# A change to a kernel

A Trainium2 kernel in Tile. Each change is traced through the code before it is run; then its result is given, and at the end why.

## The inputs

From the reference program:

~~~python
D_MODEL = 1024
BATCH = 1
SEQ = 512
DEPTH = 1
A_GROUPS = 4
A_GROUP_DIM = 128
A_WIDTH = A_GROUPS * A_GROUP_DIM
CHUNK = 128
N_HEADS = 4
HEAD_DIM = 128
B_WIDTH = N_HEADS * HEAD_DIM
KV_LATENT = 256
ROT_DIM = HEAD_DIM // 4
IDX_HEADS = 4
IDX_DIM = 64
IDX_ROT = IDX_DIM // 4
TOPK_MAX = 256
Q_BLOCK = 128
ROPE_THETA = 500000.0
N_BRANCHES = 2
PEER_HEADS = 8
PEER_KEY_DIM = 256
PEER_HALF = PEER_KEY_DIM // 2
N_KEYS = 128
N_EXPERTS = N_KEYS * N_KEYS
PEER_TOPK = 16
PEER_BLOCK = 128
EPS = 1e-6
SPLITS = (A_WIDTH, A_WIDTH, B_WIDTH, KV_LATENT, IDX_HEADS * IDX_DIM, IDX_DIM, IDX_HEADS, N_BRANCHES * D_MODEL)
IN_WIDTH = sum(SPLITS)
SPLIT_OFFSETS = tuple(int(o) for o in np.cumsum(SPLITS)[:-1])
kernel_name = "hybrid_gmlp_dsa_peer_block"
_drawn_inputs = setup_inputs
def setup_inputs(seed: int = 0) -> dict:
    key = jax.random.key(seed)
    ks = jax.random.split(key, 24)
    f32 = jnp.float32
    L = DEPTH
    nrm = lambda k, shape, scale: jax.random.normal(k, shape, f32) * scale
    x = jax.random.normal(ks[0], (BATCH, SEQ, D_MODEL), f32)
    positions = jnp.broadcast_to(jnp.arange(SEQ, dtype=jnp.int32)[None, :], (BATCH, SEQ))
    return {
        "x": x,
        "positions": positions,
        "norm1_g": 1.0 + nrm(ks[1], (L, D_MODEL), 0.02),
        "w_in": nrm(ks[2], (L, D_MODEL, IN_WIDTH), D_MODEL ** -0.5),
        "v_norm_g": 1.0 + nrm(ks[3], (L, A_WIDTH), 0.02),
        "v_norm_b": nrm(ks[4], (L, A_WIDTH), 0.02),
        "spatial_w": nrm(ks[5], (L, A_GROUPS, CHUNK, CHUNK), CHUNK ** -0.5),
        "spatial_b": 1.0 + nrm(ks[6], (L, A_GROUPS, CHUNK), 0.1),
        "kv_norm_g": 1.0 + nrm(ks[7], (L, KV_LATENT), 0.02),
        "w_uk": nrm(ks[8], (L, KV_LATENT, HEAD_DIM), KV_LATENT ** -0.5),
        "w_uv": nrm(ks[9], (L, KV_LATENT, HEAD_DIM), KV_LATENT ** -0.5),
        "q_norm_g": 1.0 + nrm(ks[10], (L, HEAD_DIM), 0.02),
        "k_norm_g": 1.0 + nrm(ks[11], (L, HEAD_DIM), 0.02),
        "w_a_out": nrm(ks[12], (L, A_WIDTH, D_MODEL), A_WIDTH ** -0.5),
        "w_b_out": nrm(ks[13], (L, B_WIDTH, D_MODEL), B_WIDTH ** -0.5),
        "w_o": nrm(ks[14], (L, D_MODEL, D_MODEL), D_MODEL ** -0.5),
        "norm2_g": 1.0 + nrm(ks[15], (L, D_MODEL), 0.02),
        "peer_wq": nrm(ks[16], (L, D_MODEL, PEER_HEADS * PEER_KEY_DIM), D_MODEL ** -0.5),
        "peer_subkeys": nrm(ks[17], (L, PEER_HEADS, 2, N_KEYS, PEER_HALF), PEER_HALF ** -0.5),
        "peer_u": nrm(ks[18], (L, N_EXPERTS, D_MODEL), D_MODEL ** -0.5),
        "peer_v": nrm(ks[19], (L, N_EXPERTS, D_MODEL), 0.5 * PEER_HEADS ** -0.5),
    }
def setup_inputs(seed=0):
    import zlib
    import numpy as np
    out = dict(_drawn_inputs(seed))
    spreads = {}
    factors = {'norm1_g': 3.218,
     'v_norm_g': 27.969,
     'v_norm_b': 28.559,
     'kv_norm_g': 8.0,
     'q_norm_g': 8.0,
     'k_norm_g': 8.0,
     'norm2_g': 36.952,
     'spatial_b': 3.542}
    for name, (base, spread) in spreads.items():
        noise = np.random.default_rng([zlib.crc32(name.encode()), seed]).standard_normal(out[name].shape)
        drawn = base * np.exp(spread * noise) if base else spread * noise
        out[name] = __import__('jax').numpy.asarray(drawn.astype(out[name].dtype))
    for name, factor in factors.items():
        out[name] = (out[name] * factor).astype(out[name].dtype)
    return out
~~~

## The kernel

This version passes the check below. Parts that the changes do not touch are left out, as marked.

~~~python
import math
from contextlib import ExitStack
import concourse.bass as bass
import concourse.tile as tile
from concourse import mybir
from concourse.masks import make_identity
from concourse._compat import with_exitstack
F32 = mybir.dt.float32
F32R = mybir.dt.float32r
F16 = mybir.dt.float16
I32 = mybir.dt.int32
U32 = mybir.dt.uint32
AF = mybir.ActivationFunctionType
ALU = mybir.AluOpType
AX = mybir.AxisListType
PSUM = bass.MemoryType.PSUM
DRAM = bass.MemoryType.DRAM
P = 128
S = 512
D = 1024
NB = S // P
KC = D // P
# ... lines 23 to 27 left out
PH = 8
PK = 16
# ... lines 30 to 49 left out
def kernel_body(ctx: ExitStack, tc: tile.TileContext, x, pos, cst, wtok, wsm, wcol, wkv, spt,
                             wab, wo, wq, skt, g2b, u_rows, ut, v_rows, out, dbg=None):
    nc = tc.nc
    V, G, A, T, SY = nc.vector, nc.gpsimd, nc.scalar, nc.tensor, nc.sync
    const = ctx.enter_context(tc.tile_pool(name="const", bufs=1))
    wp = ctx.enter_context(tc.tile_pool(name="wp", bufs=3))
    ident = const.tile([P, P], F32, name="ident")
    make_identity(nc, ident)
    cs = const.tile([P, NCST], F32, name="cs")
    SY.dma_start(cs, cst)
# ... lines 60 to 72 stand in the diff
        T.matmul(ps, lh, rl, start=False, stop=False)
        T.matmul(ps, ll, rh, start=False, stop=stop)
    def rstd(pool, ss, n, shape, name):
        v = pool.tile(shape, F32, name=name + "v", tag="rs_v%d" % shape[-1])
        r = pool.tile(shape, F32, name=name + "r", tag="rs_r%d" % shape[-1])
        t = pool.tile(shape, F32, name=name + "t", tag="rs_t%d" % shape[-1])
        V.tensor_scalar(v, ss, 1.0 / n, EPS, ALU.mult, ALU.add)
        A.activation(t, v, AF.Sqrt)
        V.reciprocal(r, t)
        V.tensor_tensor(t, r, r, ALU.mult)
        V.tensor_tensor(t, t, v, ALU.mult)
        V.tensor_scalar(t, t, -0.5, 1.5, ALU.mult, ALU.add)
        V.tensor_tensor(r, r, t, ALU.mult)
        return r
    def norm_transpose(pool, psp, hi, lo, gain, rows):
        ss = pool.tile([P, NB], F32, name="ss")
        for b in range(NB):
            sq = pool.tile([P, D], F32, name="sq", bufs=1)
            A.activation(sq, rows(b), AF.Square, accum_out=ss[:, b:b + 1])
        r = rstd(pool, ss, D, [P, NB], "n")
        xs = []
        for b in range(NB):
            t = pool.tile([P, D], F32, name="xs", bufs=NB)
            A.activation(t, rows(b), AF.Copy, scale=r[:, b:b + 1])
            xs.append(t)
        for k in range(KC):
            ps = psp.tile([P, S], F32, name="ps_tr", tag="mm")
            for b in range(NB):
                T.transpose(ps[:, b * P:(b + 1) * P], xs[b][:, k * P:(k + 1) * P], ident)
            g = gain[:, k:k + 1]
            A.activation(hi[:, k, :], ps, AF.Copy, scale=g)
# ... lines 104 to 110 stand in the diff
        ry = c1.enter_context(tc.tile_pool(name="ry", bufs=1, side="right"))
        sgp = c1.enter_context(tc.tile_pool(name="sgp", bufs=10, side="right"))
        yah = ry.tile([P, 4, S], F32R, name="yah")
        yal = ry.tile([P, 4, S], F32R, name="yal")
        ybh = ry.tile([P, 4, S], F32R, name="ybh")
        ybl = ry.tile([P, 4, S], F32R, name="ybl")
        xh = tpool.tile([P, KC, S], F32R, name="xh", tag="th")
        xl = tpool.tile([P, KC, S], F32R, name="xl", tag="tl")
        cos = const.tile([P, NB, 16], F32, name="cos")
        sin = const.tile([P, NB, 16], F32, name="sin")
        with tc.tile_pool(name="rp", bufs=1) as rp:
# ... lines 122 to 149 left out
            a0 = sub_mul(rem, a1, 2.0 ** 9)
# ... lines 151 to 172 left out
        with tc.tile_pool(name="xin", bufs=1, reuse_waits="tile") as xp:
# ... lines 174 to 178 left out
        pp = att.enter_context(tc.tile_pool(name="pp", bufs=1, reuse_waits="tile"))
        sc = att.enter_context(tc.tile_pool(name="sc", bufs=2, reuse_waits="tile"))
        spw = pp.tile([P, 4, P], F32, name="spw")
        SY.dma_start(spw, spt)
        G.affine_select(spw, spw, pattern=[[0, 4], [1, P]], compare_op=ALU.is_ge, fill=0.0, base=0,
                        channel_multiplier=-1)
        wkvs = pp.tile([P, 2, 256], F32, name="wkvs")
        SY.dma_start(wkvs, wkv)
        def tok_group(g):
            ps = [mm.tile([P, S], F32, name=f"pt{g}_{b}", tag="mm") for b in range(NB)]
            for kp in range(4):
                hi, lo = load_w(wtok[g * 4 + kp])
                for kk in range(2):
                    k = 2 * kp + kk
                    for b in range(NB):
                        bs = slice(b * P, (b + 1) * P)
                        mm3(ps[b], xh[:, k, bs], xl[:, k, bs], hi[:, kk * 512:(kk + 1) * 512],
                            lo[:, kk * 512:(kk + 1) * 512], k == 0, k == KC - 1)
            return ps
        ps = tok_group(2)
        ck = [sc.tile([P, S], F32, name=f"ck{b}", tag="tk", bufs=10) for b in range(NB)]
# ... lines 200 to 206 stand in the diff
        A.copy(smh[:, :KC * NS], smr[:, :KC * NS])
        G.tensor_tensor(sml[:, :KC * NS], smr[:, :KC * NS], smh[:, :KC * NS].bitcast(F32), ALU.subtract)
        kiw = [pp.tile([P, NS], F32, name=f"kiw{b}") for b in range(NB)]
        for b in range(NB):
            pk = sm.tile([P, S], F32, name="pk", tag="sm")
            bs = slice(b * P, (b + 1) * P)
            for k in range(KC):
                ks = slice(k * NS, (k + 1) * NS)
                mm3(pk[:, :NS], xh[:, k, bs], xl[:, k, bs], smh[:, ks], sml[:, ks], k == 0, k == KC - 1)
            A.copy(kiw[b], pk[:, :NS])
        def rope(t, b, nh, w, half):
# ... lines 218 to 220 left out
            cc = cos[:, b, ::st].unsqueeze(1).to_broadcast([P, nh, half])
# ... lines 222 to 238 left out
        for b in range(1, NB):
            pq = sm.tile([P, S], F32, name="pq", tag="sm")
            for h in range(IH):
                T.transpose(pq[:ID, h * P:(h + 1) * P], ck[b][:, 256 + h * ID:256 + (h + 1) * ID], ident)
            A.copy(qit[b], pq[:ID, :].rearrange("p (h t) -> p h t", h=IH))
        madd = []
        for b in range(NB):
            n = (b + 1) * P
            m = pp.tile([P, n], F32, name=f"madd{b}")
            madd.append(m)
            if b == 0:
                G.memset(m, 0.0)
# ... lines 251 to 261 stand in the diff
                    V.tensor_scalar(s, rl, w, None, ALU.mult)
                else:
                    V.scalar_tensor_tensor(s, rl, w, s, ALU.mult, ALU.add)
            dg = s[:, b * P:n]
            G.affine_select(dg, dg, pattern=[[-1, P]], compare_op=ALU.is_ge, fill=FILL, base=0, channel_multiplier=1)
            for r in range(16):
                m8 = sc.tile([P, 8], F32, name="m8", tag="m8")
                V.max(m8, s)
                V.match_replace(s, m8, s, MARK)
# ... lines 271 to 277 stand in the diff
            A.activation(sq, ck[b][:, :256], AF.Square, accum_out=ss[:, b:b + 1])
        rc = rstd(sc, ss, LAT, [P, NB], "c")
        for b in range(NB):
            V.scalar_tensor_tensor(ck[b][:, :256], ck[b][:, :256], rc[:, b:b + 1], c("kvg"), ALU.mult, ALU.mult)
        for k in range(2):
            pc = sm.tile([P, S], F32, name="pc", tag="sm")
            for b in range(NB):
                T.transpose(pc[:, b * P:(b + 1) * P], ck[b][:, k * P:(k + 1) * P], ident)
            A.copy(cnT[k], pc)
        kk_ = []
        ss = sc.tile([P, NB], F32, name="ss_k", tag="ss1")
        for b in range(NB):
# ... lines 290 to 295 left out
            sq = sc.tile([P, 256], F32, name="sqc", tag="sqc")
            A.activation(sq[:, :P], kb, AF.Square, accum_out=ss[:, b:b + 1])
            kk_.append(kb)
        rk = rstd(sc, ss, HD, [P, NB], "k")
        pkt = sm.tile([P, S], F32, name="pkt2", tag="sm")
        for b in range(NB):
            V.scalar_tensor_tensor(kk_[b], kk_[b], rk[:, b:b + 1], c("kg"), ALU.mult, ALU.mult)
            rope(kk_[b], b, 1, HD, 16)
            T.transpose(pkt[:, b * P:(b + 1) * P], kk_[b], ident)
        A.copy(kT, pkt)
        ps = tok_group(1)
        qT = []
        qs = [sc.tile([P, S], F32, name=f"qs{b}", tag="tk", bufs=10) for b in range(NB)]
# ... lines 309 to 315 stand in the diff
        for b in range(NB):
            for h in range(NH):
                qv = qs[b][:, h * HD:(h + 1) * HD]
                V.scalar_tensor_tensor(qv, qv, rq[:, b * NH + h:b * NH + h + 1], c("qg"), ALU.mult, ALU.mult)
            rope(qs[b], b, NH, HD, 16)
            pq = sm.tile([P, S], F32, name="pq2", tag="sm")
            for h in range(NH):
                T.transpose(pq[:, h * P:(h + 1) * P], qs[b][:, h * HD:(h + 1) * HD], ident)
            qT.append(sc.tile([P, S], F32, name=f"qT{b}", tag="tk", bufs=10))
            A.copy(qT[b], pq)
        ps = tok_group(0)
        vs = [sc.tile([P, S], F32, name=f"vs{b}", tag="tk", bufs=10) for b in range(NB)]
# ... lines 328 to 336 left out
        for b in range(NB):
            V.tensor_scalar(vs[b], vs[b], mv[:, b, 0:1], rv[:, b:b + 1], ALU.subtract, ALU.mult)
            G.tensor_tensor(vs[b], vs[b], c("vg"), ALU.mult)
            G.tensor_tensor(vs[b], vs[b], c("vb"), ALU.add)
        def col_tile(i):
            hi, lo = load_w(wcol[i])
            ps = mm.tile([P, S], F32, name=f"pcol{i}", tag="mm")
            for k in range(KC):
                ks = slice(k * P, (k + 1) * P)
                mm3(ps, hi[:, ks], lo[:, ks], xh[:, k, :], xl[:, k, :], k == 0, k == KC - 1)
            return ps
        def put_split(hi, lo, src):
            A.copy(hi, src)
# ... lines 350 to 362 stand in the diff
        def attend(b):
            n = (b + 1) * P
            ph = []
# ... lines 366 to 377 stand in the diff
                ph.append(pr)
            pts = []
            for k in range(b + 1):
# ... lines 381 to 387 stand in the diff
            for k in range(b + 1):
                T.matmul(py, vv[:, k, :], pts[k], start=k == 0, stop=k == b)
            bs = slice(b * P, (b + 1) * P)
            pyv = py.rearrange("p (h t) -> p h t", h=NH)
            A.copy(ybh[:, :, bs], pyv)
            V.tensor_tensor(ybl[:, :, bs], pyv, ybh[:, :, bs].bitcast(F32), ALU.subtract)
        sg = {}
        def gate_tile(i):
            ps = col_tile(4 + i)
            t = (sgp if len(sg) < 10 else sgq).tile([P, S], F32, name=f"sg{i}", tag="sg")
            A.activation(t, ps, AF.Sigmoid)
            sg[i] = t
        for b in range(NB):
            attend(b)
        for i in range(5):
            gate_tile(i)
# ... lines 404 to 410 stand in the diff
            gate_tile(8 + i)
        mh = tpool.tile([P, KC, S], F32R, name="mh", tag="th")
        ml = tpool.tile([P, KC, S], F32R, name="ml", tag="tl")
        for i in range(8):
            hi, lo = load_w(wab[i])
            pa = mm.tile([P, S], F32, name="pwa", tag="mm")
            pb = mm.tile([P, S], F32, name="pwb", tag="mm")
            for g in range(4):
                ks = slice(g * P, (g + 1) * P)
                mm3(pa, hi[:, ks], lo[:, ks], yah[:, g, :], yal[:, g, :], g == 0, g == 3)
            for g in range(4):
                ks = slice((4 + g) * P, (5 + g) * P)
                mm3(pb, hi[:, ks], lo[:, ks], ybh[:, g, :], ybl[:, g, :], g == 0, g == 3)
            t1 = sc.tile([P, S], F32, name="mt1")
            t2 = sc.tile([P, S], F32, name="mt2")
            V.tensor_tensor(t1, pa, sg[i], ALU.mult)
            V.tensor_tensor(t2, pb, sg[8 + i], ALU.mult)
# ... lines 428 to 434 stand in the diff
                hi, lo = load_w(wo[hf * 4 + kp])
                for kk in range(2):
                    k = 2 * kp + kk
                    for b in range(NB):
                        bs = slice(b * P, (b + 1) * P)
# ... lines 440 to 626 stand in the diff
            V.tensor_tensor(pl, pr, ph.bitcast(F32), ALU.subtract)
            for b in range(NB - 1):
                bs = slice(b * P, (b + 1) * P)
# ... lines 630 to 643 stand in the diff
    for k in f:
        if k not in ("x", "positions"):
            f[k] = f[k][0]
    w_in = f["w_in"]
    def tok(w):
        return w.reshape(4, 2, P, 512).transpose(0, 2, 1, 3).reshape(4, P, D)
    def col(w):
        n = w.shape[1] // P
        return w.reshape(KC, P, n, P).transpose(2, 1, 0, 3).reshape(n, P, D)
# ... lines 653 to 677 left out
_NAMES = ["x", "pos", "cst", "wtok", "wsm", "wcol", "wkv", "spt", "wab", "wo", "wq", "skt", "g2b", "u_rows", "ut", "v_rows"]
def kernel(**inputs):
# ... lines 680 to 683 left out
    laid = _layout(inputs)
    arrays, args = {}, []
    for name in _NAMES:
        a = laid[name]
# ... lines 688 to 694 stand in the diff
~~~

## The check

Each version is built for the chip and then run in the instruction-level simulator with its race detector on. The run must end, and the outputs must be finite and agree with the reference within bounds. A version can fail by a data race, a semaphore race, a deadlock, NaN or inf, wrong values, a read of memory that it has not written, or a refusal by the build. The simulator fills memory that was never written with NaN and refuses most reads of bytes that still belong to an earlier tile. Tile gives a tile its slot at its first write; tiles of one tag take their slots in the order in which the code first writes them, while other ready work may be reordered; a deadlock over slots is found when the kernel is built.

## Change 1, to the kernel above

~~~diff
--- before.py
+++ after.py
@@ -60,13 +60,17 @@
     def c(n):
         a, b = CO[n]
         return cs[:, a:b]
-    def load_w(src, lo_eng=None):
-        raw = wp.tile([P, D], F32, name="wraw", tag="wraw", bufs=2)
+    last_lo = [None]
+    RAW = 4
+    def load_w(src, lo_eng=None, wp=wp, raws=RAW):
+        raw = wp.tile([P, D], F32, name="wraw", tag="wraw", bufs=raws)
         hi = wp.tile([P, D], F32R, name="whi", tag="whi")
         lo = wp.tile([P, D], F32R, name="wlo", tag="wlo")
         SY.dma_start(raw, src)
         A.copy(hi, raw)
-        (lo_eng or G).tensor_tensor(lo, raw, hi.bitcast(F32), ALU.subtract)
+        ins = (lo_eng or G).tensor_tensor(lo, raw, hi.bitcast(F32), ALU.subtract)
+        if lo_eng is None:
+            last_lo[0] = ins
         return hi, lo
     def mm3(ps, lh, ll, rh, rl, start, stop):
         T.matmul(ps, lh, rh, start=start, stop=False)
@@ -104,7 +108,6 @@
             V.scalar_tensor_tensor(lo[:, k, :], ps, g, hi[:, k, :].bitcast(F32), ALU.mult, ALU.subtract)
         return xs
     tpool = ctx.enter_context(tc.tile_pool(name="tpool", bufs=1))
-    h2 = None
     with ExitStack() as c1:
         mm = c1.enter_context(tc.tile_pool(name="mm", bufs=6, space=PSUM))
         sm = c1.enter_context(tc.tile_pool(name="sm", bufs=2, space=PSUM))
@@ -200,7 +203,7 @@
         for b in range(NB):
             (A.copy if b % 2 else V.tensor_copy)(ck[b], ps[b])
         NS = 68
-        smr = wp.tile([P, D], F32, name="wraw", tag="wraw", bufs=2)
+        smr = wp.tile([P, D], F32, name="wraw", tag="wraw", bufs=RAW)
         smh = wp.tile([P, D], F32R, name="whi", tag="whi")
         sml = wp.tile([P, D], F32R, name="wlo", tag="wlo")
         SY.dma_start(smr[:, :KC * NS], wsm)
@@ -251,11 +254,11 @@
                 G.affine_select(m, m, pattern=[[-1, P]], compare_op=ALU.is_ge, fill=NEG, base=0,
                                 channel_multiplier=1)
                 continue
-            s = sc.tile([P, S], F32, name="score", tag="w", bufs=14)[:, :n]
+            s = sc.tile([P, S], F32, name="score", tag="w", bufs=12)[:, :n]
             for h in range(IH):
                 pl = sm.tile([P, S], F32, name="pl", tag="sm")
                 T.matmul(pl[:, :n], qit[b][:, h, :], kit[:, :n], start=True, stop=True)
-                rl = sc.tile([P, S], F32, name="rl", tag="w", bufs=14)[:, :n]
+                rl = sc.tile([P, S], F32, name="rl", tag="w", bufs=12)[:, :n]
                 A.activation(rl, pl[:, :n], AF.Relu, scale=ID ** -0.5 * IH ** -0.5)
                 w = kiw[b][:, ID + h:ID + h + 1]
                 if h == 0:
@@ -271,7 +274,7 @@
             V.tensor_scalar(m, s, MARK, NEG, ALU.not_equal, ALU.mult)
         kT = pp.tile([P, S], F32, name="kT")
         vv = pp.tile([P, NB, P], F32, name="vv")
-        cnT = [sc.tile([P, S], F32, name=f"cnT{k}", tag="w", bufs=14) for k in range(2)]
+        cnT = [sc.tile([P, S], F32, name=f"cnT{k}", tag="w", bufs=12) for k in range(2)]
         ss = sc.tile([P, NB], F32, name="ss_ckv", tag="ss1")
         for b in range(NB):
             sq = sc.tile([P, 256], F32, name="sqc", tag="sqc")
@@ -309,7 +312,7 @@
         ssq = sc.tile([P, NB * NH], F32, name="ss_q", tag="ss16")
         for b in range(NB):
             (A.copy if b % 2 else V.tensor_copy)(qs[b], ps[b])
-            sq = sc.tile([P, S], F32, name="sqq", tag="w", bufs=14)
+            sq = sc.tile([P, S], F32, name="sqq", tag="w", bufs=12)
             G.tensor_tensor(sq, qs[b], qs[b], ALU.mult)
             V.tensor_reduce(ssq[:, b * NH:(b + 1) * NH], sq.rearrange("p (h w) -> p h w", h=NH), AX.X, ALU.add)
         rq = rstd(sc, ssq, HD, [P, NB * NH], "q")
@@ -350,13 +353,13 @@
             V.tensor_tensor(lo, src, hi.bitcast(F32), ALU.subtract)
         for g in range(4):
             ps = col_tile(g)
-            ug = sc.tile([P, S], F32, name="ug", tag="w", bufs=14)
+            ug = sc.tile([P, S], F32, name="ug", tag="w", bufs=12)
             A.activation(ug, ps, AF.Gelu_apprx_tanh)
             pz = sm.tile([P, S], F32, name="pz", tag="sm")
             for b in range(NB):
                 T.matmul(pz[:, b * P:(b + 1) * P], vs[b][:, g * P:(g + 1) * P], spw[:, g, :], start=True, stop=True)
             sbg = c("sb")[:, g * P:(g + 1) * P].unsqueeze(1).to_broadcast([P, NB, P])
-            t = sc.tile([P, S], F32, name="zt", tag="w", bufs=14)
+            t = sc.tile([P, S], F32, name="zt", tag="w", bufs=12)
             V.tensor_tensor(t.rearrange("p (b t) -> p b t", b=NB), pz.rearrange("p (b t) -> p b t", b=NB), sbg, ALU.add)
             V.tensor_tensor(t, t, ug, ALU.mult)
             put_split(yah[:, g, :], yal[:, g, :], t)
@@ -366,12 +369,12 @@
             for h in range(NH):
                 pa = sm.tile([P, S], F32, name="pa", tag="sm")
                 T.matmul(pa[:, :n], qT[b][:, h * P:(h + 1) * P], kT[:, :n], start=True, stop=True)
-                t = sc.tile([P, S], F32, name="at", tag="w", bufs=14)[:, :n]
+                t = sc.tile([P, S], F32, name="at", tag="w", bufs=12)[:, :n]
                 mx = sc.tile([P, 4], F32, name="mx", tag="mx", bufs=4)
                 V.tensor_tensor_reduce(out=t, in0=pa[:, :n], in1=madd[b], scale=1.0, scalar=FILL, op0=ALU.add,
                                        op1=ALU.max, accum_out=mx[:, 0:1])
                 V.tensor_scalar(mx[:, 1:2], mx[:, 0:1], -ATT_SCALE, None, ALU.mult)
-                pr = sc.tile([P, S], F32, name="pr", tag="w", bufs=14)[:, :n]
+                pr = sc.tile([P, S], F32, name="pr", tag="w", bufs=12)[:, :n]
                 A.activation(pr, t, AF.Exp, bias=mx[:, 1:2], scale=ATT_SCALE, accum_out=mx[:, 2:3])
                 V.reciprocal(mx[:, 3:4], mx[:, 2:3])
                 V.tensor_scalar(pr, pr, mx[:, 3:4], None, ALU.mult)
@@ -381,7 +384,7 @@
                 pt = sm.tile([P, S], F32, name="ptr", tag="sm")
                 for h in range(NH):
                     T.transpose(pt[:, h * P:(h + 1) * P], ph[h][:, k * P:(k + 1) * P], ident)
-                pT = sc.tile([P, S], F32, name="pT", tag="w", bufs=14)
+                pT = sc.tile([P, S], F32, name="pT", tag="w", bufs=12)
                 (A.copy if k % 2 else V.tensor_copy)(pT, pt)
                 pts.append(pT)
             py = sm.tile([P, S], F32, name="py", tag="sm")
@@ -404,7 +407,10 @@
             gate_tile(8 + i)
         att.close()
         sgq = c1.enter_context(tc.tile_pool(name="sgq", bufs=6, side="right"))
-        h2 = ctx.enter_context(tc.tile_pool(name="h2p", bufs=1)).tile([P, NB, D], F32, name="h2")
+        h2l = ctx.enter_context(tc.tile_pool(name="h2l", bufs=1)).tile([P, D], F32, name="h2l")
+        h2c = ExitStack()
+        h2d = h2c.enter_context(tc.tile_pool(name="h2d", bufs=1)).tile([P, NB - 1, D], F32, name="h2d")
+        h2 = [h2d[:, b, :] for b in range(NB - 1)] + [h2l]
         sc = c1.enter_context(tc.tile_pool(name="sc2", bufs=3, side="right"))
         for i in range(5, 8):
             gate_tile(i)
@@ -428,7 +434,7 @@
             G.tensor_tensor(t1, t1, t2, ALU.add)
             put_split(mh[:, i, :], ml[:, i, :], t1)
         for b in range(NB):
-            SY.dma_start(h2[:, b, :], x[b * P:(b + 1) * P, :])
+            SY.dma_start(h2[b], x[b * P:(b + 1) * P, :])
         for hf in range(2):
             ps = [mm.tile([P, S], F32, name=f"po{hf}_{b}", tag="mm") for b in range(NB)]
             for kp in range(4):
@@ -440,187 +446,255 @@
                         mm3(ps[b], mh[:, k, bs], ml[:, k, bs], hi[:, kk * 512:(kk + 1) * 512],
                             lo[:, kk * 512:(kk + 1) * 512], k == 0, k == KC - 1)
             for b in range(NB):
-                hv = h2[:, b, hf * 512:(hf + 1) * 512]
+                hv = h2[b][:, hf * 512:(hf + 1) * 512]
                 V.tensor_tensor(hv, hv, ps[b], ALU.add)
     if dbg == 1:
         for b in range(NB):
             SY.dma_start(out[b * P:(b + 1) * P, :], h2[:, b, :])
         return
     ND = S - P
-    TC = 32
+    TC = 16
+    TO = 8
     NCH = ND // TC
+    JG = 8
+    AHEAD = 80
+    KEPT = 24
+    EARLY = 2
     GS = 2.0 ** 15
     dram = ctx.enter_context(tc.tile_pool(name="dram", bufs=1, space=DRAM))
     gd = dram.tile([P, NCH, P, TC], F32, name="gd")
-    ad = dram.tile([P, P, ND], F32, name="ad")
-    spp = ctx.enter_context(tc.tile_pool(name="spp", bufs=1))
+    hd = dram.tile([P, NB - 1, D], F32, name="hd")
+    psa = ctx.enter_context(tc.tile_pool(name="psa", bufs=2, space=PSUM))
+    hh = tpool.tile([P, KC, S], F32R, name="hh", tag="th")
+    hl = tpool.tile([P, KC, S], F32R, name="hl", tag="tl")
+    spp = ctx.enter_context(tc.tile_pool(name="spp", bufs=1, side="right"))
     hn3 = spp.tile([P, D], F32, name="hn3")
     dots = spp.tile([P, P], F32, name="dots")
     coef = spp.tile([P, P], F32, name="coef")
     gate3 = spp.tile([P, P], F32, name="gate3")
     eid = spp.tile([P, P], I32, name="eid")
-    gat = ctx.enter_context(tc.tile_pool(name="gat", bufs=3))
-    hh = tpool.tile([P, KC, S], F32R, name="hh", tag="th")
-    hl = tpool.tile([P, KC, S], F32R, name="hl", tag="tl")
-    with ExitStack() as c2:
-        mm = c2.enter_context(tc.tile_pool(name="mm2", bufs=3, space=PSUM))
-        sm = c2.enter_context(tc.tile_pool(name="sm2", bufs=2, space=PSUM))
-        gp = c2.enter_context(tc.tile_pool(name="gp", bufs=3, space=PSUM))
+    gat = ctx.enter_context(tc.tile_pool(name="gat", bufs=3, side="right"))
+    with tc.tile_pool(name="pst", bufs=3, space=PSUM) as pst:
+        SY.dma_start(hd, h2d)
         with tc.tile_pool(name="xin2", bufs=1, reuse_waits="tile") as xp:
             g2t = xp.tile([P, D], F32, name="g2t")
             SY.dma_start(g2t, g2b)
-            xs = norm_transpose(xp, mm, hh, hl, c("g2"), lambda b: h2[:, b, :])
+            xs = norm_transpose(xp, pst, hh, hl, c("g2"), lambda b: h2[b])
             G.tensor_tensor(hn3, xs[NB - 1], g2t, ALU.mult)
+    h2c.close()
+    ad = dram.tile([AHEAD - KEPT, P, ND], F32, name="ad")
+    spill = ctx.enter_context(tc.tile_pool(name="spill", bufs=2, reuse_waits="tile"))
+    stash = ctx.enter_context(tc.tile_pool(name="stash", bufs=KEPT + 1, reuse_waits="tile"))
+    def expert_in(j):
+        hi, lo = load_w(ut[j])
+        ps = psa.tile([P, S], F32, name="pa", tag="pa")
+        for k in range(KC):
+            kk = slice(k * P, (k + 1) * P)
+            mm3(ps[:, :ND], hi[:, kk], lo[:, kk], hh[:, k, :ND], hl[:, k, :ND], k == 0, k == KC - 1)
+        if KEPT <= j < AHEAD:
+            a = spill.tile([P, ND], F32, name="actd")
+            A.activation(a, ps[:, :ND], AF.Gelu_apprx_tanh)
+            SY.dma_start(ad[j - KEPT], a)
+            return None
+        a = stash.tile([P, ND], F32, name="act")
+        A.activation(a, ps[:, :ND], AF.Gelu_apprx_tanh)
+        return a
+    def gather(table, s):
+        t = gat.tile([P, D], F32, name="gt", tag="gt")
+        with tc.issue_after(last_lo[0].ins):
+            G.indirect_dma_start(out=t, out_offset=None, in_=table,
+                                 in_offset=bass.IndirectOffsetOnAxis(ap=eid[:, s:s + 1], axis=0))
+        return t
+    def sparse_in(s):
+        t = gather(u_rows, s)
+        V.tensor_tensor_reduce(out=t, in0=t, in1=hn3, scale=1.0, scalar=0.0, op0=ALU.mult, op1=ALU.add,
+                               accum_out=dots[:, s:s + 1])
+        if s % PK == PK - 1:
+            hs = slice(s - PK + 1, s + 1)
+            A.activation(coef[:, hs], dots[:, hs], AF.Gelu_apprx_tanh)
+            V.tensor_tensor(coef[:, hs], coef[:, hs], gate3[:, hs], ALU.mult)
+    def sparse_out(s):
+        t = gather(v_rows, s)
+        V.scalar_tensor_tensor(h2l, t, coef[:, s:s + 1], h2l, ALU.mult, ALU.add)
+    acts = []
+    n_in = 0
+    def ahead(n, sparse=True):
+        nonlocal n_in
+        for _ in range(min(n, AHEAD - len(acts))):
+            acts.append(expert_in(len(acts)))
+            if sparse and len(acts) % EARLY == 0:
+                sparse_in(n_in)
+                n_in += 1
+    with ExitStack() as c2:
+        sm = c2.enter_context(tc.tile_pool(name="sm2", bufs=3, space=PSUM))
+        gp = c2.enter_context(tc.tile_pool(name="gp", bufs=3, space=PSUM))
         kp = c2.enter_context(tc.tile_pool(name="kp", bufs=1, reuse_waits="tile"))
-        ks = c2.enter_context(tc.tile_pool(name="ks", bufs=2, reuse_waits="tile"))
-        oh = c2.enter_context(tc.tile_pool(name="oh", bufs=6, reuse_waits="tile"))
-        chp = c2.enter_context(tc.tile_pool(name="chp", bufs=2, reuse_waits="tile"))
-        sk = kp.tile([P, 16, P], F32, name="sk")
-        SY.dma_start(sk, skt)
         iota_i = kp.tile([P, P], I32, name="iota_i")
         G.iota(iota_i, pattern=[[1, P]], base=0, channel_multiplier=0)
         iota = kp.tile([P, P], F16, name="iota")
         V.tensor_copy(iota, iota_i)
-        it16 = kp.tile([P, PK], F32, name="it16")
-        V.tensor_copy(it16, iota_i[:, :PK])
+        it16 = iota[:, :PK]
+        iob = kp.tile([P, TO, P], F16, name="iob")
+        V.tensor_copy(iob, iota.unsqueeze(1).to_broadcast([P, TO, P]))
         order = [NB - 1] + list(range(NB - 1))
         top_s = [kp.tile([P, PH, 2, PK], F32, name=f"top_s{b}") for b in range(NB)]
         top_i = [kp.tile([P, PH, 2, PK], U32, name=f"top_i{b}") for b in range(NB)]
-        best = [kp.tile([P, PH, PK], F32, name=f"best{b}") for b in range(NB)]
-        bpos = [kp.tile([P, PH, PK], U32, name=f"bpos{b}") for b in range(NB)]
         def top16(vals, idx, src):
             V.max(vals[:, :8], src)
             V.max_index(idx[:, :8], vals[:, :8], src)
             V.match_replace(src, vals[:, :8], src, MARK)
             V.max(vals[:, 8:], src)
             V.max_index(idx[:, 8:], vals[:, 8:], src)
-        for h in range(PH):
-            subs = []
-            for p in range(2):
-                hp = 2 * h + p
-                hi, lo = load_w(wq[hp])
-                ps = mm.tile([P, S], F32, name="pq", tag="mm")
-                for k in range(KC):
-                    kk = slice(k * P, (k + 1) * P)
-                    mm3(ps, hi[:, kk], lo[:, kk], hh[:, k, :], hl[:, k, :], k == 0, k == KC - 1)
-                qt = ks.tile([P, S], F32, name="qt")
-                A.copy(qt, ps)
-                pu = sm.tile([P, S], F32, name="psub", tag="sm")
-                for b in range(NB):
-                    T.matmul(pu[:, b * P:(b + 1) * P], qt[:, b * P:(b + 1) * P], sk[:, hp, :], start=True, stop=True)
-                sub = ks.tile([P, S], F32, name="sub", bufs=4)
-                A.copy(sub, pu)
-                subs.append(sub)
-            for b in order:
+        with tc.tile_pool(name="kq", bufs=2, reuse_waits="tile") as kq:
+            sk = kq.tile([P, 16, P], F32, name="sk", bufs=1)
+            SY.dma_start(sk, skt)
+            for h in range(PH):
+                subs = []
                 for p in range(2):
-                    top16(top_s[b][:, h, p, :], top_i[b][:, h, p, :], subs[p][:, b * P:(b + 1) * P])
-                cand = ks.tile([P, PK, PK], F32, name="cand")
-                V.tensor_tensor(cand, top_s[b][:, h, 0, :].unsqueeze(2).to_broadcast([P, PK, PK]),
-                                top_s[b][:, h, 1, :].unsqueeze(1).to_broadcast([P, PK, PK]), ALU.add)
-                top16(best[b][:, h, :], bpos[b][:, h, :], cand.rearrange("p a b -> p (a b)"))
+                    hp = 2 * h + p
+                    hi, lo = load_w(wq[hp])
+                    ps = psa.tile([P, S], F32, name="pq", tag="pa")
+                    for k in range(KC):
+                        kk = slice(k * P, (k + 1) * P)
+                        mm3(ps, hi[:, kk], lo[:, kk], hh[:, k, :], hl[:, k, :], k == 0, k == KC - 1)
+                    qt = kq.tile([P, S], F32, name="qt")
+                    A.copy(qt, ps)
+                    pu = sm.tile([P, S], F32, name="psub", tag="sm")
+                    for b in range(NB):
+                        T.matmul(pu[:, b * P:(b + 1) * P], qt[:, b * P:(b + 1) * P], sk[:, hp, :], start=True,
+                                 stop=True)
+                    sub = kq.tile([P, S], F32, name="sub", bufs=6)
+                    A.copy(sub, pu)
+                    subs.append(sub)
+                for b in order:
+                    for p in range(2):
+                        top16(top_s[b][:, h, p, :], top_i[b][:, h, p, :], subs[p][:, b * P:(b + 1) * P])
+        ks = c2.enter_context(tc.tile_pool(name="ks", bufs=2, reuse_waits="tile"))
+        chp = c2.enter_context(tc.tile_pool(name="chp", bufs=2, reuse_waits="tile"))
+        oh = c2.enter_context(tc.tile_pool(name="oh", bufs=2, reuse_waits="tile"))
+        RECT = ((0, 1, 16, 0), (1, 3, 8, 16), (4, 4, 4, 40), (8, 8, 1, 56))
         def choose(b):
-            ti = ks.tile([P, PH, 2, PK], F32, name="ti")
+            cand = ks.tile([P, PH, 64], F32, name="cand", bufs=1)
+            for a0, na, nb, o in RECT:
+                V.tensor_tensor(cand[:, :, o:o + na * nb].rearrange("p h (a b) -> p h a b", a=na),
+                                top_s[b][:, :, 0, a0:a0 + na].unsqueeze(3).to_broadcast([P, PH, na, nb]),
+                                top_s[b][:, :, 1, :nb].unsqueeze(2).to_broadcast([P, PH, na, nb]), ALU.add)
+            best = ks.tile([P, PH, PK], F32, name="best")
+            bpos = ks.tile([P, PH, PK], U32, name="bpos")
+            for h in range(PH):
+                top16(best[:, h, :], bpos[:, h, :], cand[:, h, :])
+            ti = ks.tile([P, PH, 2, PK], F16, name="ti")
             V.tensor_copy(ti, top_i[b])
+            p_ = bpos.rearrange("p h k -> p (h k)")
+            p8 = ks.tile([P, P], U32, name="p8")
+            p4 = ks.tile([P, P], U32, name="p4")
+            V.tensor_scalar(p8, p_, 3, None, ALU.logical_shift_right)
+            V.tensor_scalar(p4, p_, 2, None, ALU.logical_shift_right)
+            qa = ks.tile([P, P], F32, name="qa")
+            qb = ks.tile([P, P], F32, name="qb")
+            t = ks.tile([P, P], F32, name="qt4")
+            V.tensor_scalar(qa, p8, -1.0, 0.0, ALU.add, ALU.max)
+            V.scalar_tensor_tensor(qa, p4, -6.0, qa, ALU.add, ALU.max)
+            V.scalar_tensor_tensor(qa, p_, -48.0, qa, ALU.add, ALU.max)
+            V.tensor_scalar(qb, qa, 8.0, 8.0, ALU.mult, ALU.add)
+            V.scalar_tensor_tensor(qb, qa, 16.0, qb, ALU.mult, ALU.min)
+            V.tensor_scalar(t, qa, 4.0, 24.0, ALU.mult, ALU.add)
+            V.tensor_tensor(qb, qb, t, ALU.min)
+            V.scalar_tensor_tensor(qb, qa, 48.0, qb, ALU.add, ALU.min)
+            V.tensor_tensor(qb, p_, qb, ALU.subtract)
             ij = []
-            for p in range(2):
-                qi = ks.tile([P, P], U32, name="qi")
-                src = bpos[b].rearrange("p h k -> p (h k)")
-                if p == 0:
-                    V.tensor_scalar(qi, src, 4, None, ALU.logical_shift_right)
-                else:
-                    V.tensor_scalar(qi, src, 15, None, ALU.bitwise_and)
-                qf = ks.tile([P, P], F32, name="qf")
-                V.tensor_copy(qf, qi)
-                eq = ks.tile([P, P, PK], F32, name="eq", bufs=1)
-                V.tensor_tensor(eq, qf.unsqueeze(2).to_broadcast([P, P, PK]),
+            for p, q in ((0, qa), (1, qb)):
+                eq = ks.tile([P, P, PK], F16, name="eq", bufs=1)
+                V.tensor_tensor(eq, q.unsqueeze(2).to_broadcast([P, P, PK]),
                                 it16.unsqueeze(1).to_broadcast([P, P, PK]), ALU.is_equal)
                 ev = eq.rearrange("p (h k) n -> p h k n", h=PH)
-                V.tensor_tensor(ev, ev, ti[:, :, p, :].unsqueeze(2).to_broadcast([P, PH, PK, PK]), ALU.mult)
+                G.tensor_tensor(ev, ev, ti[:, :, p, :].unsqueeze(2).to_broadcast([P, PH, PK, PK]), ALU.mult)
+                for w in (8, 4, 2):
+                    V.tensor_tensor(eq[:, :, :w], eq[:, :, :w], eq[:, :, w:2 * w], ALU.add)
                 r = ks.tile([P, P], F32, name=f"key{p}")
-                V.tensor_reduce(r, eq, AX.X, ALU.add)
+                V.tensor_tensor(r, eq[:, :, 0], eq[:, :, 1], ALU.add)
                 ij.append(r)
             g = ks.tile([P, PH, PK], F32, name="gate")
-            V.tensor_tensor(g, best[b], best[b][:, :, 0:1].to_broadcast([P, PH, PK]), ALU.subtract)
+            V.tensor_tensor(g, best, best[:, :, 0:1].to_broadcast([P, PH, PK]), ALU.subtract)
             A.activation(g, g, AF.Exp)
             sg = ks.tile([P, PH], F32, name="gsum")
             V.tensor_reduce(sg, g, AX.X, ALU.add)
             V.reciprocal(sg, sg)
             V.tensor_tensor(g, g, sg.unsqueeze(2).to_broadcast([P, PH, PK]), ALU.mult)
             return ij[0], ij[1], g.rearrange("p h k -> p (h k)")
+        ahead(2, False)
         ki, kj, g = choose(NB - 1)
         V.tensor_copy(gate3, g)
         V.scalar_tensor_tensor(eid, ki, float(P), kj, ALU.mult, ALU.add)
         for b in range(NB - 1):
+            ahead(2)
             tr = []
             for n, src in enumerate(choose(b)):
                 pt = sm.tile([P, S], F32, name="pgt", tag="sm")
                 T.transpose(pt[:, :P], src, ident)
-                t = ks.tile([P, P], F32, name=f"tr{n}")
+                t = ks.tile([P, P], F32 if n == 2 else F16, name=f"tr{n}")
                 A.activation(t, pt[:, :P], AF.Copy, scale=GS if n == 2 else 1.0)
                 tr.append(t)
             iT, jT, gT = tr
-            g16 = ks.tile([P, P], F16, name="g16")
-            V.tensor_copy(g16, gT)
-            ghi = ks.tile([P, P], F32, name="ghi")
-            V.tensor_copy(ghi, g16)
+            ghi = ks.tile([P, P], F16, name="ghi")
+            V.tensor_copy(ghi, gT)
             glo = ks.tile([P, P], F32, name="glo")
             V.tensor_tensor(glo, gT, ghi, ALU.subtract)
             for cc in range(P // TC):
                 ch = chp.tile([P, P, TC], F32, name="ch")
-                for t4 in range(0, TC, 4):
-                    pg = gp.tile([P, 4, P], F32, name="pg")
-                    for u in range(4):
-                        t = cc * TC + t4 + u
-                        oi = oh.tile([P, P], F16, name="oi")
-                        o1 = oh.tile([P, P], F16, name="o1")
-                        o2 = oh.tile([P, P], F16, name="o2")
-                        V.tensor_scalar(oi, iota, iT[:, t:t + 1], None, ALU.is_equal)
-                        V.tensor_scalar(o1, iota, jT[:, t:t + 1], ghi[:, t:t + 1], ALU.is_equal, ALU.mult)
-                        V.tensor_scalar(o2, iota, jT[:, t:t + 1], glo[:, t:t + 1], ALU.is_equal, ALU.mult)
-                        T.matmul(pg[:, u, :], oi, o1, start=True, stop=False)
-                        T.matmul(pg[:, u, :], oi, o2, start=False, stop=True)
-                    A.activation(ch[:, :, t4:t4 + 4].rearrange("p j t -> p t j"), pg, AF.Copy, scale=1.0 / GS)
+                for to in range(0, TC, TO):
+                    t0 = cc * TC + to
+                    def over(a):
+                        return a[:, t0:t0 + TO].unsqueeze(2).to_broadcast([P, TO, P])
+                    ahead(1)
+                    o1 = oh.tile([P, TO, P], F16, name="o1")
+                    ib = oh.tile([P, TO, P], F16, name="ib")
+                    jb = oh.tile([P, TO, P], F16, name="jb")
+                    A.copy(ib, over(iT))
+                    A.copy(jb, over(jT))
+                    V.tensor_tensor(ib, iob, ib, ALU.is_equal)
+                    V.tensor_tensor(jb, iob, jb, ALU.is_equal)
+                    V.tensor_tensor(o1, jb, over(ghi), ALU.mult)
+                    (G if (t0 // TO) % 2 else V).tensor_tensor(jb, jb, over(glo), ALU.mult)
+                    for t4 in range(0, TO, 4):
+                        pg = gp.tile([P, 4, P], F32, name="pg")
+                        for u in range(4):
+                            T.matmul(pg[:, u, :], ib[:, t4 + u, :], o1[:, t4 + u, :], start=True, stop=False)
+                            T.matmul(pg[:, u, :], ib[:, t4 + u, :], jb[:, t4 + u, :], start=False, stop=True)
+                        A.activation(ch[:, :, to + t4:to + t4 + 4].rearrange("p j t -> p t j"), pg, AF.Copy,
+                                     scale=1.0 / GS)
                 SY.dma_start(gd[:, b * (P // TC) + cc], ch)
-        def gather(table, s):
-            t = gat.tile([P, D], F32, name="gt")
-            G.indirect_dma_start(out=t, out_offset=None, in_=table,
-                                 in_offset=bass.IndirectOffsetOnAxis(ap=eid[:, s:s + 1], axis=0))
-            return t
-        for j in range(P):
-            hi, lo = load_w(ut[j])
-            ps = mm.tile([P, S], F32, name="pa", tag="mm")
-            for k in range(KC):
-                kk = slice(k * P, (k + 1) * P)
-                mm3(ps[:, :ND], hi[:, kk], lo[:, kk], hh[:, k, :ND], hl[:, k, :ND], k == 0, k == KC - 1)
-            a = ks.tile([P, ND], F32, name="act", bufs=3)
-            A.activation(a, ps[:, :ND], AF.Gelu_apprx_tanh)
-            SY.dma_start(ad[j], a)
-            t = gather(u_rows, j)
-            V.tensor_tensor_reduce(out=t, in0=t, in1=hn3, scale=1.0, scalar=0.0, op0=ALU.mult, op1=ALU.add,
-                                   accum_out=dots[:, j:j + 1])
-            if j % PK == PK - 1:
-                hs = slice(j - PK + 1, j + 1)
-                A.activation(coef[:, hs], dots[:, hs], AF.Gelu_apprx_tanh)
-                V.tensor_tensor(coef[:, hs], coef[:, hs], gate3[:, hs], ALU.mult)
+        ahead(P)
     with ExitStack() as c3:
         yp = c3.enter_context(tc.tile_pool(name="yp", bufs=1, space=PSUM))
         gr = c3.enter_context(tc.tile_pool(name="gr", bufs=2, reuse_waits="tile"))
+        wv = c3.enter_context(tc.tile_pool(name="wv", bufs=2, reuse_waits="tile"))
         cp = c3.enter_context(tc.tile_pool(name="cp", bufs=3, reuse_waits="tile"))
-        JG = 8
         ys = [[yp.tile([P, 512], F32, name=f"y{b}_{hf}") for hf in range(2)] for b in range(NB - 1)]
         vt = v_rows.rearrange("(i j) d -> j i d", j=P)
-        h3 = h2[:, NB - 1, :]
+        todo = [(sparse_in, s) for s in range(n_in, P)] + [(sparse_out, s) for s in range(P)]
+        n_todo, n_load, done = len(todo), 2 * P - AHEAD, [0, 0]
+        def feed():
+            done[0] += 1
+            while done[1] * n_load < n_todo * done[0]:
+                f, s = todo[done[1]]
+                f(s)
+                done[1] += 1
         for j in range(P):
             if j % JG == 0:
                 gt = gr.tile([P, NCH, JG, TC], F32, name="gg")
                 SY.dma_start(gt, gd[:, :, j:j + JG, :])
-                at = gr.tile([P, JG, ND], F32, name="ag")
-                SY.dma_start(at, ad[j:j + JG].rearrange("j p t -> p j t"))
-            jj = j % JG
-            hi, lo = load_w(vt[j])
-            pr = cp.tile([P, ND], F32, name="pr")
-            V.tensor_tensor(pr.rearrange("p (c t) -> p c t", c=NCH), at[:, jj, :].rearrange("p (c t) -> p c t", c=NCH),
-                            gt[:, :, jj, :], ALU.mult)
+            room = KEPT - 3 - max(0, KEPT - j) + max(0, j - AHEAD)
+            while len(acts) < min(P, AHEAD + min(room, (P - AHEAD) * (j + 1) // P)):
+                acts.append(expert_in(len(acts)))
+                feed()
+            if acts[j] is None:
+                acts[j] = stash.tile([P, ND], F32, name="act")
+                SY.dma_start(acts[j], ad[j - KEPT])
+            hi, lo = load_w(vt[j], None if j % 2 else V, wv, 3)
+            pr = cp.tile([P, ND], F32, name="pr", bufs=2)
+            V.tensor_tensor(pr.rearrange("p (c t) -> p c t", c=NCH), acts[j].rearrange("p (c t) -> p c t", c=NCH),
+                            gt[:, :, j % JG, :], ALU.mult)
             ph = cp.tile([P, ND], F32R, name="ph")
             pl = cp.tile([P, ND], F32R, name="pl")
             A.copy(ph, pr)
@@ -630,14 +704,15 @@
                 for hf in range(2):
                     ds = slice(hf * 512, (hf + 1) * 512)
                     mm3(ys[b][hf], ph[:, bs], pl[:, bs], hi[:, ds], lo[:, ds], j == 0, j == P - 1)
-            t = gather(v_rows, j)
-            V.scalar_tensor_tensor(h3, t, coef[:, j:j + 1], h3, ALU.mult, ALU.add)
-        SY.dma_start(out[(NB - 1) * P:, :], h3)
+            feed()
+        SY.dma_start(out[(NB - 1) * P:, :], h2l)
         for b in range(NB - 1):
+            hr = gat.tile([P, D], F32, name="hr", tag="gt")
+            SY.dma_start(hr, hd[:, b, :])
             for hf in range(2):
-                hv = h2[:, b, hf * 512:(hf + 1) * 512]
+                hv = hr[:, hf * 512:(hf + 1) * 512]
                 V.tensor_tensor(hv, hv, ys[b][hf], ALU.add)
-            SY.dma_start(out[b * P:(b + 1) * P, :], h2[:, b, :])
+            SY.dma_start(out[b * P:(b + 1) * P, :], hr)
 def _layout(inputs):
     import numpy as np
     f = {k: np.asarray(v) for k, v in inputs.items()}
@@ -688,7 +763,7 @@
         arrays[f"in_{name}"] = a
         args.append(nc.dram_tensor(f"in_{name}", a.shape, mybir.dt.from_np(a.dtype), kind="ExternalInput").ap())
     args.append(nc.dram_tensor("out_0", (S, D), F32, kind="ExternalOutput").ap())
-    with tile.TileContext(nc) as tc:
+    with tile.TileContext(nc, schedule_with_timeline_sim=True) as tc:
         kernel_body(tc, *args)
     r = _run(nc, [arrays], core_ids=[0])
     return r.results[0]["out_0"].reshape(1, S, D)
~~~

### Trace

1. The diff, in order.
- `load_w`: tag `wraw` goes from 2 to 4 slots, pool and slot count become arguments, and `last_lo` holds the last Pool subtraction.
- `smr`: same tag, `bufs=RAW`.
- Tag `w` in `sc`: 14 to 12 slots.
- `h2` becomes a list: `h2l` [P,1024] plus `h2d` [P,3,1024], which is saved to DRAM `hd`.
- Second phase: TC=16, NCH=24; pools `psa`, `pst`, right-side `spp` and `gat`, `spill`, `stash` (25 slots); DRAM `ad` [56,P,384].
- Routing: 64 candidates per head, a new decode, F16 one-hots in batches of 8 tokens.
- Expert inputs: 80 ahead, 24 kept, 56 spilled. The last 48 are interleaved with the output loop, along with the sparse gathers through `feed`.
- End: `hr` reloads `hd`. Timeline scheduling is switched on.

2. Tag `w` at 12. `attend(3)` is the worst: four `at`, four `pr`, four `pT`, 12 tiles in all. Does the twelfth wait on something later? Each `at` dies at its Exp, and the `pr` tiles die at their transposes, all traced before `py`. No later block asks for a thirteenth tile. `score` with four `rl` needs five. Closed by the count of 12.

3. Stack order. `h2l` and then `h2d` are opened on the left after `att.close()`. `c1` pops `sc2`, `sgq`, `sgp` and `ry` on the right. `xin2` opens and closes above `h2d`, `h2c.close()` pops `h2d`, and then `spill` and `stash` open. `SY.dma_start(hd, h2d)` and the norm's reads precede the close, so the release depends on them. `h2l` lies beneath and stays. The `dbg == 1` branch would index a list, but `kernel` passes no `dbg`.

4. PSUM banks. The norm: `psa` 2 + `pst` 3 = 5. Routing: 2 + `sm2` 3 + `gp` 3 = 8. Output: 2 + six `y` tiles = 8. `pg` [P,4,128] F32 is 2048 bytes, one bank. Each `start=True` pair in `pg` closes before the next begins, so clearing the bank's written-bits, which the Trainium skill's PSUM page describes, hurts no open group. The `ys` groups each own a bank.

5. SBUF in the output loop, in bytes. `wp` (4+3+3)·4096 = 40960; `tpool` 32768; `h2l` 4096; `spp` 6144; `gat` 12288; `spill` 3072; `stash` 25·1536 = 38400. Subtotal 137728. `gr` 2·12288 = 24576; `wv` (3+2+2)·4096 = 28672; `cp` 3072+4608+4608 = 12288. Subtotal 203264. `ident`, `cos` and `sin` add 1024, giving 204288. The Trainium skill's SBUF page gives about 208 KiB usable, leaving about 8,500 for `cs`. The printed uses of `cs` are kvg 256, kg 128, qg 128, vg 512, vb 512 and sb 512, 2048 floats or 8192 bytes. Two gain vectors of 8 bring it to 8256, leaving about 290 bytes. `NCST` is in the omitted lines; a few frequency columns would still fit. It is tight but no overflow follows from the printed lines.

6. SBUF in routing. Base 137728+1024+about 8300 = 147052. `kp`: 512+256+2048+4096+4096 = 11008. `ks` is about 21 KB (`eq` 4096, `cand` 2048, the rest doubled small tiles), `chp` 16384, `oh` 12288. The sum is about 208000 bytes, near 5 KB under. `kq` (8192+4096+12288) is closed before `ks` opens. Phase one grows by 8192 in `wp` and shrinks by 4096; its full total cannot be formed.

7. Candidate set. The sixteen best sums need only (a+1)(b+1) ≤ 16. `RECT` gives a=0 with 16, a=1..3 with 8, a=4..7 with 4, a=8..15 with 1: 16+24+16+8 = 64. At a=4 the need is b ≤ 2, at a=8 b=0, so all are covered and every column of `cand` is written. The operands have three free dimensions, within the three 3-D patterns of the Trainium skill's DVE operand page.

8. Decode. p=15: max(0, 3-6, -33) = 0. p=16: p8=2 gives 1. p=39: max(3, 3, -9) = 3. p=40: max(4, 4, -8) = 4. p=55: max(5, 7, 7) = 7. p=56: max(6, 8, 8) = 8. p=63: 15. Row starts are min(8a+8, 16a, 4a+24, a+48): a=0→0, 1→16, 3→32, 4→40, 7→52, 8→56, 15→63. All agree with `RECT`, so `qb` is right.

9. F16 selection. Keys reach 127 and are exact. The product with `ti` leaves one nonzero of 16; folds at w = 8, 4, 2 and the last add into F32 keep it. In-place folds read `[w:2w]`, disjoint from what is written. No `tensor_reduce` accumulates into F16.

10. One-hot batch. `iob` holds iota for 8 tokens, `ib` and `jb` become equality masks, and `o1 = jb*ghi` is traced before `jb` is overwritten with `jb*glo`. Could the Pool multiply overtake the Vector read? Tile orders a write after an earlier read of the same tile, even across engines. Gates scaled by 2^15 stay ≤ 32768, below the F16 maximum; the remainder is small. No Pool operand is in PSUM. `ch` columns `to+t4` run 0..12 in fours; `gd` index `b*8+cc` runs 0..23, all written.

11. `ahead`. The calls make 2 + 6 + 48 = 56, then `ahead(P)` reaches 80. Acts 0..23 hold 24 stash slots; 24..79 write `ad[0..55]`. Sparse entries come at even lengths after the first 2, so `n_in` = 39. `eid`, `gate3` and `hn3` are written before the first `sparse_in(0)`.

12. Stash in the output loop. j=0: room = -3, none added. j=4: room 1 and 48·5//128 = 1, act 80 is made; live = 20+1. j=24: room 21, the ramp gives 9, plus one reload. j=55: 21 extras plus one reload, 22 of 25. j=80: 21 extras, len 101. j=101: min(42, 38), len 118. j=127: len 128. Each index exists when read. Act 80 is held over 56 reloads; would rotation trap a reload behind it? Slots are taken from a free pool, so the reloads use the other free slots and no cycle forms.

13. `feed`. Calls: 48 + 128 = 176 = `n_load`. The work list is 89 + 128 = 217 and is exhausted at call 176. Every `sparse_in` precedes `sparse_out(0)`, so all of `coef` is written, the last group at s=127. The store of `h2l` is traced after the last update.

14. `issue_after(last_lo[0].ins)`. Could the edge close a cycle? The target is a Pool subtraction already traced, and the gather is on Pool too; the edge points backwards. `load_w` has run before any gather, and even-j Vector splits leave `last_lo` alone. The gather's index column comes from the tracked `eid`.

15. Tail. `hr` takes a `gt` slot of equal size, reads `hd` written before `h2c.close()`, and adds `ys` with one PSUM input. The DRAM tiles `hd`, `ad` and `gd` are Tile tiles, so their write-to-read DMA order is carried by semaphores, as the Trainium skill's DMA page requires.

16. Weighing. No fault was found. The tightest places are the output-phase space, a few hundred bytes under with `NCST` unseen, and the long-held stash tiles. The riskiest new access is the reload `acts[j] = stash.tile(...)` beside 21 held acts, closed by `room = KEPT - 3 - max(0, KEPT - j) + max(0, j - AHEAD)` against 25 slots. The forecast is that the version passes, with a build refusal for space as the main alternative.

Verdict before the run: it passes the check (chance of passing: 80 in 100).

### Result

The version passed the check.

## Why change 1 passed

A near version deadlocked:

~~~text
DeadlockException: Deadlock detected!
Tile gg_11250 (needed by I-11251, InstDMACopy from kernel.py::679) is waiting for a slot of tag 'gg' (without tag= or offset=, a tile's tag is its name) of pool 'gr' (bufs=2); all of that tag's slots are held by gg_10265, gg_10760.
[cut]
~~~

From that version to this one (the hunks that bear on the fault; 16 others are left out):

~~~diff
--- before.py
+++ after.py
@@ -457,6 +458,7 @@
     NCH = ND // TC
     JG = 8
-    AHEAD = 52
+    AHEAD = 80
     KEPT = 24
+    EARLY = 2
     GS = 2.0 ** 15
     dram = ctx.enter_context(tc.tile_pool(name="dram", bufs=1, space=DRAM))
@@ -678,5 +685,6 @@
                 gt = gr.tile([P, NCH, JG, TC], F32, name="gg")
                 SY.dma_start(gt, gd[:, :, j:j + JG, :])
-            while len(acts) < AHEAD + (P - AHEAD) * (j + 1) // P:
+            room = KEPT - 3 - max(0, KEPT - j) + max(0, j - AHEAD)
+            while len(acts) < min(P, AHEAD + min(room, (P - AHEAD) * (j + 1) // P)):
                 acts.append(expert_in(len(acts)))
                 feed()
@@ -684,6 +692,6 @@
                 acts[j] = stash.tile([P, ND], F32, name="act")
                 SY.dma_start(acts[j], ad[j - KEPT])
-            hi, lo = load_w(vt[j], None if j % 2 else V)
-            pr = cp.tile([P, ND], F32, name="pr")
+            hi, lo = load_w(vt[j], None if j % 2 else V, wv, 3)
+            pr = cp.tile([P, ND], F32, name="pr", bufs=2)
             V.tensor_tensor(pr.rearrange("p (c t) -> p c t", c=NCH), acts[j].rearrange("p (c t) -> p c t", c=NCH),
                             gt[:, :, j % JG, :], ALU.mult)
~~~

The easiest place to break is pool `stash`, with KEPT + 1 = 25 slots. Act `j` leaves only when loop trip `j` reads it, and a spilled act also needs a slot for its reload.

`room = KEPT - 3 - max(0, KEPT - j) + max(0, j - AHEAD)` holds kept and extra acts to 21 after the early trips (24 at j=0, before any extra), so a reload makes 22.

The near version has no `room`. With `AHEAD = 52`, its loop target gives 24 extras at j=41 plus one reload, 25. At j=42 it gives 25 extras, so the reload of act 42 needs a 26th slot. The first extra, act 52, is freed only at j=52, which lies behind act 42. The message names `gg`, not `stash`. Likely the stopped trips keep `gg` tiles unread (those of j=40 and j=48), so the next load finds both `gr` slots held.

Raising `AHEAD` alone would not have helped: with 80 and no cap, j=66 has 25 extras plus a reload (not run). The deciding rule, from the task text and the code: a slot comes free only after its last reader, and tiles of one tag are first written in code order.

On a chip. No chip run of this version is shown, and a pass in the simulator leaves that open.

The trace in hindsight. The forecast was right. Step 12 decided it: it ran the live `stash` tiles trip by trip and closed on `room` against 25 slots; 22 at j=55 recounts. It did not work out what happens without the cap. Steps 5 and 6 rested on an approximate size for `cs`, since `NCST` is in left-out lines; the pass settles that the space fits. Step 12's free-pool premise is consistent with the run.

To carry over. When tiles made ahead share a pool with tiles reloaded in order, count at every trip the kept, extra and reloaded ones against the slots, up to the trip that frees the first extra.
